# A change to a kernel

A Trainium2 kernel in Tile. Each change is traced through the code before it is run; then its result is given, and at the end why.

## The inputs

From the reference program:

~~~python
D_MODEL = 1024
BATCH = 1
SEQ = 512
DEPTH = 2
MEM_TOKENS = 256
N_BRANCH = 4
BRANCH_DIM = 512
CONV_DIM = 512
CONV_WIDTH = 3
DSA_HEADS = 8
DSA_HEAD_DIM = 64
IDX_HEADS = 8
IDX_DIM = 64
TOPK_MAX = 256
Q_BLOCK = 128
HG_HEADS = 4
HG_DK = 128
HG_DV = 128
HG_CHUNK = 64
MEM_HEADS = 4
MEM_HEAD_DIM = 128
ROPE_THETA = 500000.0
ROT_DIM = DSA_HEAD_DIM // 4
FFN_DIM = ((8 * D_MODEL // 3 + 255) // 256) * 256
EPS = 1e-6
SPLIT_SIZES = (CONV_DIM, CONV_DIM, CONV_DIM,
               DSA_HEADS * DSA_HEAD_DIM, DSA_HEAD_DIM, DSA_HEAD_DIM,
               IDX_HEADS * IDX_DIM, IDX_DIM, IDX_HEADS,
               HG_HEADS * HG_DK, HG_HEADS * HG_DK, HG_HEADS * HG_DV, HG_HEADS * HG_DV,
               MEM_HEADS * MEM_HEAD_DIM,
               N_BRANCH * D_MODEL)
IN_COLS = sum(SPLIT_SIZES)
kernel_name = 'hybrid_gated_conv_dsa_hgrn2_mem'
_drawn_inputs = setup_inputs
def setup_inputs(seed: int = 0) -> dict:
    key = jax.random.key(seed)
    ks = jax.random.split(key, 20)
    f32 = jnp.float32
    def nrm(k, shape, scale):
        return jax.random.normal(k, shape, f32) * scale
    def gain(k, shape):
        return 1.0 + 0.02 * jax.random.normal(k, shape, f32)
    return {
        'x': nrm(ks[0], (BATCH, SEQ, D_MODEL), 1.0),
        'mem': nrm(ks[1], (BATCH, MEM_TOKENS, D_MODEL), 1.0),
        'positions': jnp.broadcast_to(jnp.arange(SEQ, dtype=jnp.int32), (BATCH, SEQ)),
        'norm_mix': gain(ks[2], (DEPTH, D_MODEL)),
        'w_in': nrm(ks[3], (DEPTH, D_MODEL, IN_COLS), D_MODEL ** -0.5),
        'conv_w': nrm(ks[4], (DEPTH, CONV_WIDTH, CONV_DIM), CONV_WIDTH ** -0.5),
        'dsa_q_norm': gain(ks[5], (DEPTH, DSA_HEAD_DIM)),
        'dsa_k_norm': gain(ks[6], (DEPTH, DSA_HEAD_DIM)),
        'hgrn_lower_bounds': nrm(ks[7], (DEPTH, HG_HEADS * HG_DK), 0.5),
        'hgrn_out_norm': gain(ks[8], (DEPTH, HG_DV)),
        'mem_norm': gain(ks[9], (D_MODEL,)),
        'mem_w_kv': nrm(ks[10], (DEPTH, D_MODEL, 2 * MEM_HEADS * MEM_HEAD_DIM), D_MODEL ** -0.5),
        'mem_q_norm': gain(ks[11], (DEPTH, MEM_HEAD_DIM)),
        'mem_k_norm': gain(ks[12], (DEPTH, MEM_HEAD_DIM)),
        'w_lift': nrm(ks[13], (DEPTH, N_BRANCH, BRANCH_DIM, D_MODEL), BRANCH_DIM ** -0.5),
        'w_out': nrm(ks[14], (DEPTH, D_MODEL, D_MODEL), D_MODEL ** -0.5),
        'norm_ffn': gain(ks[15], (DEPTH, D_MODEL)),
        'ffn_w_up': nrm(ks[16], (DEPTH, D_MODEL, 2 * FFN_DIM), D_MODEL ** -0.5),
        'ffn_w_down': nrm(ks[17], (DEPTH, FFN_DIM, D_MODEL), FFN_DIM ** -0.5),
    }
def setup_inputs(seed=0):
    import zlib
    import numpy as np
    out = dict(_drawn_inputs(seed))
    spreads = {}
    factors = {'dsa_q_norm': 8.0,
     'dsa_k_norm': 8.0,
     'hgrn_lower_bounds': 4.192,
     'hgrn_out_norm': 5.98,
     'mem_norm': 8.0,
     'mem_q_norm': 8.0,
     'mem_k_norm': 8.0,
     'norm_ffn': 2.704}
    for name, (base, spread) in spreads.items():
        noise = np.random.default_rng([zlib.crc32(name.encode()), seed]).standard_normal(out[name].shape)
        drawn = base * np.exp(spread * noise) if base else spread * noise
        out[name] = __import__('jax').numpy.asarray(drawn.astype(out[name].dtype))
    for name, factor in factors.items():
        out[name] = (out[name] * factor).astype(out[name].dtype)
    return out
~~~

## The kernel

This version passes the check below. Parts that the changes do not touch are left out, as marked.

~~~python
import math
from contextlib import ExitStack
from itertools import chain, cycle
import numpy as np
import concourse.bass as bass
import concourse.tile as tile
from concourse import mybir
from concourse.masks import make_identity
from concourse._compat import with_exitstack
F32 = mybir.dt.float32
F32R = mybir.dt.float32r
I32 = mybir.dt.int32
# ... lines 13 to 17 left out
P = 128
S = 512
NT = S // P
D = 1024
KD = D // P
DEPTH = 2
MEM = 256
HD = 64
ROT = 16
# ... lines 27 to 32 left out
C_AX, C_AB, C_AC, C_DQ, C_DK, C_IQ, C_IK = 0, 512, 1024, 1536, 2048, 2176, 2688
C_GQ, C_GF, C_GI, C_GG, C_MQ, C_GATE = 2760, 3272, 3784, 4296, 4808, 5320
# ... lines 35 to 60 left out
def hybrid_trunk(ctx: ExitStack, tc: tile.TileContext, x, mem, positions, norm_mix, w_in, conv_w,
# ... lines 62 to 67 left out
    state = ctx.enter_context(tc.tile_pool(name="state", bufs=1))
    wpool = ctx.enter_context(tc.tile_pool(name="weights", bufs=2))
# ... lines 70 to 76 left out
                    at=lambda: pa.tile([P, 512], F32, name="at", bufs=AT_BUFS),
# ... lines 78 to 92 left out
    def A(dst, src, func, **kw):
        names = tables.get(func, ())
        name = table["set"] if table["set"] in names else next(iter(names), None)
        if name is not None and name != table["set"]:
            load = act.preload_act_table_set(name)
            for u in table["users"]:
                tc.add_manual_dep(load.ins, u.name, order, reason="table set")
            table.update(set=name, load=load.ins, users=[])
        i = act.activation(dst, src, func, **kw)
        if name is not None:
            tc.add_manual_dep(i.ins, table["load"].name, order, reason="table set")
            table["users"].append(i.ins)
        return i
# ... lines 106 to 140 left out
    ps = tr_ps()
    for _ in range(WARM):
        pe.matmul(ps[:, :P], ones_d, ones_d, start=True, stop=True)
    rows_m = sp.tile([KD, P], F32, name="rows_m")
# ... lines 145 to 160 left out
    prm_m = consts.tile([P, KD], F32, name="prm_m")
# ... lines 162 to 164 left out
        ps = at_ps()
# ... lines 166 to 170 left out
    def g_mix(l, c):
        return prm[:, l * KD + c:l * KD + c + 1]
    def g_ffn(l, c):
        return prm[:, 16 + l * KD + c:16 + l * KD + c + 1]
# ... lines 175 to 181 left out
    gq_b, gk_b = [], []
    for l in range(DEPTH):
        a = sp.tile([P, HD], F32, name=f"gq_raw{l}")
        nc.gpsimd.dma_start(a, bass.AP(tensor=dsa_q_norm.tensor, offset=dsa_q_norm.offset + l * HD,
                                       ap=[[0, P], [1, HD]]))
        g = consts.tile([P, HD], F32, name=f"gq{l}")
        dve.tensor_scalar(g, a, HD ** -0.5, None, op0=OP.mult)
        gq_b.append(g)
        b = consts.tile([P, HD], F32, name=f"gk{l}")
        nc.gpsimd.dma_start(b, bass.AP(tensor=dsa_k_norm.tensor, offset=dsa_k_norm.offset + l * HD,
                                       ap=[[0, P], [1, HD]]))
        gk_b.append(b)
    def rstd(dst, ms, y, a):
        A(y, ms, AF.Ln, bias=eps[:, 0:1])
        A(y, y, AF.Exp, scale=-0.5, bias=half[:, 0:1])
        i = A(a, y, AF.Square, scale=2.0)
# ... lines 198 to 204 left out
    def sigmoid(dst, z, e):
        A(e, z, AF.Abs)
        A(e, e, AF.Exp, scale=-1.0)
        A(e, e, AF.Ln, bias=one[:, 0:1])
# ... lines 209 to 213 left out
            raw = wpool.tile([P, 2048], F32, name="w_raw", bufs=RAW_BUFS)[:, :kt * n].rearrange("p (k n) -> p k n", n=n)
# ... lines 215 to 238 left out
        def tile(self, k, j):
            hi, lo = self.at(k)
            return hi[:, j * P:(j + 1) * P], lo[:, j * P:(j + 1) * P]
    def wchunk(src, kt, n):
        return Chunk(src, kt, n)
# ... lines 244 to 253 left out
    def tokens(w, a, t, ps, k0=0, kt=None):
        kt = w.kt if kt is None else kt
        for k in range(k0, k0 + w.kt):
            mm3(ps, pair(a, k, slice(t * P, (t + 1) * P)), w.at(k - k0), k == 0, k == kt - 1)
    def mm3(ps, a, b, first, last, go_on=False):
        ah, al = a
        bh, bl = b
        pe.matmul(ps, ah, bh, start=first, stop=False, skip_group_check=go_on)
        pe.matmul(ps, ah, bl, start=False, stop=False, skip_group_check=go_on)
        return pe.matmul(ps, al, bh, start=False, stop=last, skip_group_check=go_on)
    x_dram = nc.dram_tensor("x_spill", [P, KD, S], F32, kind="Internal").ap()
    kv_dram = [nc.dram_tensor(f"kv{l}", [P, 4, 2, 2, MEM], F32, kind="Internal").ap() for l in range(DEPTH)]
    def new_h():
        return (state.tile([P, KD, S], F32R, name="h_hi", bufs=1),
                state.tile([P, KD, S], F32R, name="h_lo", bufs=1))
    def h_chunk(h, ssq, c, gain, xs):
        hi, lo = (like(x[:, c, :], xs) for x in h)
        A(hi, xs, AF.Copy, scale=gain)
# ... lines 272 to 276 left out
    def square(ssq, c, xs):
        if c == 0:
            A(like(ssq, xs), xs, AF.Square)
        else:
            sq = state.tile([P, S], F32, name="sq", bufs=2)
            A(like(sq, xs), xs, AF.Square)
            dve.tensor_add(ssq, ssq, sq)
    def new_ssq():
        return state.tile([P, S], F32, name="ssq", bufs=1)
    def scratch512(n):
        return state.tile([P, S], F32, name="sq", bufs=2)[:, :n]
    def norm_feature(ssq):
        ps = tr_ps()
        pe.matmul(ps, ones_d, ssq, start=True, stop=True)
# ... lines 291 to 294 left out
        ps = tr_ps()
# ... lines 296 to 306 left out
    cos2 = consts.tile([P, NT, ROT], F32, name="cos2")
    sin2 = consts.tile([P, NT, ROT], F32, name="sin2")
    pos_i = sp.tile([NT, P], I32, name="pos_i")
    nc.gpsimd.dma_start(pos_i, positions.rearrange("b (c p) -> (b c) p", p=P))
    def rope_tables():
# ... lines 312 to 314 left out
        ps = tr_ps()
# ... lines 316 to 318 left out
        r = rp.tile([P, NT, ROT // 2], F32, name="r")
        ex = np.arange(0, ROT, 2, dtype=np.float32) / np.float32(ROT)
        freq = np.float32(1.0) / np.power(np.float32(ROPE_THETA), ex, dtype=np.float32)
        for j in range(ROT // 2):
            dve.tensor_scalar(r[:, :, j], pos, float(freq[j]), None, op0=OP.mult)
        r = r.rearrange("p a b -> p (a b)")
        def tt(name):
            return rp.tile([P, NT * ROT // 2], F32, name=name)
        def nearest(dst, src, scale):
            dve.tensor_scalar(dst, src, scale, None, op0=OP.mult)
            dve.tensor_scalar(dst, dst, 1.5 * 2.0 ** 23, None, op0=OP.add)
            dve.tensor_scalar(dst, dst, -1.5 * 2.0 ** 23, None, op0=OP.add)
        n, q, qa, y2, sn, cs, t1 = (tt(f"rope{i}") for i in range(7))
# ... lines 332 to 348 left out
        for d, u, v, op in ((sin2, sn, cs, OP.add), (cos2, cs, sn, OP.subtract)):
# ... lines 350 to 352 left out
            for hf in range(2):
                dve.tensor_copy(d[:, :, hf * 8:hf * 8 + 8], y2.rearrange("p (a b) -> p a b", b=ROT // 2))
# ... lines 355 to 358 left out
    mt = (sp.tile([P, KD, MEM], F32R, name="mt_hi"), sp.tile([P, KD, MEM], F32R, name="mt_lo"))
    mem_r2, mem_r8 = small(8, name="mem_r2", bufs=1), small(8, name="mem_r8", bufs=1)
    def mem_in_T(cs):
        for c in cs:
# ... lines 363 to 369 left out
            first[f"mt{c}"] = A(mt[0][:, c, :], ps[:, :MEM], AF.Copy, scale=g_mem(c))
            dve.scalar_tensor_tensor(mt[1][:, c, :], ps[:, :MEM], g_mem(c), f(mt[0][:, c, :]),
                                     op0=OP.mult, op1=OP.subtract)
    def mem_begin():
        first["prm"] = parameters(prm_m, rows_m, KD)
        mem_in_T(range(KD // 2))
        ps = at_ps()
        for _ in range(FILL):
            behind(pe.matmul(ps[:, :P], ones_d, ones_d, start=True, stop=True), "turn")
    def mem_rest():
        with tc.high_priority(offset=AHEAD):
            mem_in_T(range(KD // 2, KD))
        for t in range(2):
            behind(A(mem_sq, mem_in[:, t, :], AF.Square, scale=D ** -0.5, accum_out=mem_ss[:, t:t + 1]), "mt7")
# ... lines 384 to 386 left out
        yield from ()
    norms = []
    def first_h():
        behind(parameters(prm, rows, n_rows), "mt7")
        yield
        rope_tables()
        yield
        yield
        xin = sp.tile([P, NT, D], F32, name="xin")
        for hf in range(2):
            behind(nc.sync.dma_start(xin[:, 2 * hf:2 * hf + 2, :],
                                     x[0, hf * 2 * P:(hf + 1) * 2 * P, :].rearrange("(t p) d -> p t d", p=P)), "load")
            if hf == 0:
                yield
        xs = small(NT, "xs", 1)
        r_t = small(NT, "rstd_t", 2)
        r_b = state.tile([P, S], F32, name="rstd", bufs=1)
        for t in range(NT):
            behind(A(mem_sq, xin[:, t, :], AF.Square, scale=D ** -0.5, accum_out=xs[:, t:t + 1]), "mt7")
        rstd_into(r_t, xs, small, NT)
        xc = sp.tile([P, KD, S], F32, name="xc")
        for c in range(KD):
# ... lines 409 to 415 left out
        yield
        ps = tr_ps()
        for t in range(NT):
            diag = sp.tile([P, P], F32, name="diag", bufs=2)
            dve.tensor_scalar(diag, ident, r_t[:, t:t + 1], float(P), op0=OP.mult, op1=OP.mult)
            pe.matmul(ps[:, t * P:(t + 1) * P], ones_h, diag, start=True, stop=True)
        A(r_b, ps, AF.Copy)
        norms.extend((r_t, r_b))
    def mem_kv(l):
        kv = sp.tile([P, 4, 2, 2, MEM], F32R, name="kv", bufs=1)
        for half in range(2):
            pss = [mm_ps() for _ in range(2)]
            for k0 in (0, 4):
                w = wchunk(mem_w_kv[l][k0 * P:(k0 + 4) * P, half * 512:(half + 1) * 512], 4, 512)
                for ks, _, _ in w.parts:
                    for t in range(2):
                        for k in ks:
                            first.setdefault("product", mm3(
                                pss[t], pair(mt, k0 + k, slice(t * P, (t + 1) * P)), w.at(k),
                                k0 + k == 0, k0 + k == KD - 1))
                if k0 == 0:
                    yield
            if half:
                for t in range(2):
                    ps = pss[t].rearrange("p (h d) -> p h d", d=P)
                    hi, lo = (kv[:, :, 1, e, t * P:(t + 1) * P] for e in range(2))
                    with tc.high_priority(offset=AHEAD):
                        A(hi, ps, AF.Copy, scale=mem_r[:, t:t + 1])
                        dve.scalar_tensor_tensor(lo, ps, mem_r[:, t:t + 1], f(hi), op0=OP.mult, op1=OP.subtract)
            else:
                kus = [sp.tile([P, 4, P], F32, name="ku", bufs=2) for _ in range(2)]
                ms, r = small(8), small(8, "mk_r", 2)
                for t, ku in enumerate(kus):
                    with tc.high_priority(offset=AHEAD):
                        A(ku.rearrange("p a b -> p (a b)"), pss[t], AF.Copy)
                for t, ku in enumerate(kus):
                    sq = scratch512(S).rearrange("p (a b) -> p a b", b=P)
                    A(sq, ku, AF.Square, scale=P ** -0.5)
                    dve.tensor_reduce(ms[:, 4 * t:4 * t + 4], sq, axis=AX.X, op=OP.add)
# ... lines 455 to 457 left out
                for t, ku in enumerate(kus):
                    dve.tensor_mul(ku, ku, r[:, 4 * t:4 * t + 4, None].to_broadcast([P, 4, P]))
                for q in range(2):
# ... lines 461 to 466 left out
                    A(hi, ps, AF.Copy, scale=col(68 + l))
                    dve.scalar_tensor_tensor(lo, ps, col(68 + l), f(hi), op0=OP.mult, op1=OP.subtract)
            nc.scalar.dma_start(kv_dram[l][:, :, half], f(kv[:, :, half]))
            yield
# ... lines 471 to 498 left out
    def mixer(l, h, norms, cm, cf):
        mix = cm.enter_context(tc.tile_pool(name="mix", bufs=1, side="right"))
        r_t, r_b = norms()
        r8_t = small(NT, name="r8_t", bufs=2)
        dve.tensor_scalar(r8_t, r_t, 8 ** -0.5, None, op0=OP.mult)
# ... lines 504 to 514 left out
        def lift(n, y, merged, last=None):
            def gates(m):
                gw = wchunk(w_in[l][:, C_GATE + n * D + m * P:C_GATE + n * D + (m + 2) * P], KD, 256)
                gs = [gate_tile()[:, :S] for _ in range(2)]
                for g, ps in zip(gs, features(gw, h, (0, 1))):
# ... lines 520 to 523 left out
                    else:
                        after(A(g, g, AF.Tanh, scale=0.5), n, m)
# ... lines 526 to 528 left out
            for m in range(0, KD, 2):
                if look:
                    gs, ahead = ahead, gates(m + 2) if m + 2 < KD else None
                else:
                    gs = gates(m)
                lw = wchunk(w_lift[l, n][:, m * P:(m + 2) * P], 4, 256)
# ... lines 535 to 547 left out
                yield
# ... lines 549 to 569 left out
        def conv_branch(y):
            for c2 in range(2):
                us = [gate_tile(), gate_tile()]
                w = wchunk(w_in[l][:, C_AX + c2 * 256:C_AX + (c2 + 1) * 256], KD, 256)
# ... lines 574 to 577 left out
                yield
                w = wchunk(w_in[l][:, C_AC + c2 * 256:C_AC + (c2 + 1) * 256], KD, 256)
                for j, ps in enumerate(features(w, h, (0, 1))):
# ... lines 581 to 585 left out
                    A(v, u[:, 0:S], AF.Copy, scale=g_conv(l, 0, c))
# ... lines 587 to 589 left out
                yield
                w = wchunk(w_in[l][:, C_AB + c2 * 256:C_AB + (c2 + 1) * 256], KD, 256)
                for j, ps in enumerate(features(w, h, (0, 1))):
# ... lines 593 to 597 left out
                yield
        def mem_branch(mp, y_m):
            r2 = small(NT, "r2", 1)
            dve.tensor_mul(r2, r_t, r_t)
            for q in range(2):
                w = wchunk(w_in[l][:, C_MQ + q * 256:C_MQ + (q + 1) * 256], KD, 256)
# ... lines 604 to 609 left out
                for j, pq in enumerate(features(w, h, (0, 1))):
                    qh = mp.tile([P, S], F32R, name="qg_hi", bufs=2)
                    ql = mp.tile([P, S], F32R, name="qg_lo", bufs=2)
                    sq = scratch512(S)
                    with tc.high_priority(offset=AHEAD):
                        A(qh, pq, AF.Copy, scale=col(66 + l))
                        A(sq, pq, AF.Square)
                        dve.scalar_tensor_tensor(ql, pq, col(66 + l), f(qh), op0=OP.mult, op1=OP.subtract)
                    pm = tr_ps()
                    for t in range(NT):
                        pe.matmul(pm[:, t:t + 1], sq[:, t * P:(t + 1) * P], ones_h[:, 0:1], start=True, stop=True)
# ... lines 621 to 623 left out
                    dve.scalar_tensor_tensor(rs, rs, P ** -0.5, r_t, op0=OP.mult, op1=OP.mult)
                    qgs.append((qh, ql))
                    rss.append(rs)
                yield
                for j in range(2):
                    hh, rs, k = 2 * q + j, rss[j], kvs[j]
                    v = mp.tile([P, 2, MEM], F32R, name="mv", bufs=MV_BUFS)
                    nc.sync.dma_start(f(v), kv_dram[l][:, hh, 1])
                    for hf in range(2):
# ... lines 633 to 642 left out
                        for i in range(2):
                            p = mp.tile([P, MEM], F32, name="mprob", bufs=MP_BUFS)
                            A(p, ps[:, i * MEM:(i + 1) * MEM], AF.Exp, bias=mx[:, i:i + 1],
                              scale=rs[:, 2 * hf + i:2 * hf + i + 1], accum_out=sm[:, i:i + 1])
                            prs.append(p)
                        dve.reciprocal(sm, sm)
                        pp = tr_ps()
                        for i, p in enumerate(prs):
                            dve.tensor_scalar(p, p, sm[:, i:i + 1], None, op0=OP.mult)
                            for b in range(2):
                                pe.transpose(pp[:, (2 * b + i) * P:(2 * b + i + 1) * P], p[:, b * P:(b + 1) * P], ident)
                        ph, pl = (mp.tile([P, 2, 2 * P], F32R, name=nm, bufs=1) for nm in ("mpt_hi", "mpt_lo"))
                        pp = pp.rearrange("p (a b) -> p a b", b=2 * P)
                        A(ph, pp, AF.Copy)
                        dve.tensor_sub(pl, pp, f(ph))
                        py = at_ps()[:, :2 * P]
                        for b in range(2):
                            d = slice(b * P, (b + 1) * P)
                            mm3(py, (v[:, 0, d], v[:, 1, d]), (ph[:, b, :], pl[:, b, :]), b == 0, b == 1)
                        d = slice(hf * 2 * P, (hf + 1) * 2 * P)
                        A(y_m[0][:, hh, d], py, AF.Copy)
                        dve.tensor_sub(y_m[1][:, hh, d], py, f(y_m[0][:, hh, d]))
                        yield
        def values(hv):
            ws = [wchunk(w_in[l][k0 * P:(k0 + 4) * P, C_GI:C_GI + 512], 4, 512) for k0 in (0, 4)]
            for t in range(NT):
                ps = mm_ps()
                for k in range(KD):
                    mm3(ps, pair(h, k, slice(t * P, (t + 1) * P)), ws[k // 4].at(k % 4), k == 0, k == KD - 1)
                A(hv[:, t, :], ps, AF.Copy, scale=r_t[:, t:t + 1])
            yield
        with pool_("dsa") as dp:
            qS = dp.tile([P, 8, S], F32R, name="qS")
            kS = (dp.tile([P, S], F32R, name="k_hi"), dp.tile([P, S], F32R, name="k_lo"))
            pool.memset(f(kS[1][HD:P, :]), 0.0)
            vt = dp.tile([P, NT, HD], F32, name="vt")
            biases = [causal_bias] + [dp.tile([P, (t + 1) * P], F32, name=f"bias{t}") for t in range(1, NT)]
            def dots(ps, q, k, hh, t, n):
                s = slice(t * P, (t + 1) * P)
                pe.matmul(ps, q[:, hh, s], k[0][:, :n], start=True, stop=False)
                pe.matmul(ps, q[:, hh, s], k[1][:, :n], start=False, stop=True)
            def attend(t, dp2, y_b):
                n = (t + 1) * P
                s = slice(t * P, (t + 1) * P)
                for q in range(2):
                    probs = []
                    for i in range(4):
                        ps = at_ps()[:, :n]
                        dots(ps, qS, kS, 4 * q + i, t, n)
                        p = dp2.tile([P, S], F32, name="prob", bufs=PR_BUFS)[:, :n]
                        mx, sm = small(1), small(1)
                        dve.tensor_tensor_reduce(out=p, in0=ps, in1=biases[t], scale=-1.0, scalar=-OFF * 4,
                                                 op0=OP.add, op1=OP.min, accum_out=mx)
                        A(p, p, AF.Exp, bias=mx, scale=-1.0, accum_out=sm)
                        dve.reciprocal(sm, sm)
                        A(p, p, AF.Copy, scale=sm)
                        probs.append(p)
                    pt = dp2.tile([P, NT, S], F32, name="pt", bufs=PT_BUFS)
                    for b in range(t + 1):
                        pp = tr_ps()
                        for e in range(2):
                            for i in range(2):
                                pe.transpose(pp[:, (2 * e + i) * P:(2 * e + i + 1) * P],
                                             probs[2 * i + e][:, b * P:(b + 1) * P], ident)
                        A(pt[:, b, :], pp, AF.Copy)
                    pv = tr_ps()[:, :2 * P]
                    for b in range(t + 1):
                        for e in range(2):
                            pe.matmul(pv[e * HD:(e + 1) * HD, :], vt[:, b, :], pt[:, b, e * 2 * P:(e + 1) * 2 * P],
                                      start=b == 0, stop=b == t)
                    pv = pv.rearrange("p (a b) -> p a b", b=P)
                    hi, lo = (y_b[x][:, 2 * q:2 * q + 2, s] for x in range(2))
                    A(hi, pv, AF.Copy)
                    dve.tensor_sub(lo, pv, f(hi))
                    yield
            with pool_("idx") as ip:
                iqS = ip.tile([P, 8, S], F32R, name="iqS")
                ikS = (ip.tile([P, S], F32R, name="ik_hi"), ip.tile([P, S], F32R, name="ik_lo"))
                pool.memset(f(ikS[1][HD:P, :]), 0.0)
                iw = ip.tile([P, NT, 8], F32, name="iw")
                def rope(u, heads, t):
# ... lines 724 to 738 stand in the diff
                    r = small(heads)
                    rstd_into(r, ms, small, heads)
                    dve.tensor_mul(u, u, r[:, :, None].to_broadcast([P, heads, HD]))
                    dve.tensor_mul(u, u, gain[:, None, :].to_broadcast([P, heads, HD]))
                def heads_T(dst, h0, u, heads, t):
                    ps = tr_ps()[:, :heads * HD]
                    for i in range(heads // 2):
                        pe.transpose(ps[:, i * P:(i + 1) * P], u[:, i * P:(i + 1) * P], ident)
                    ps = ps.rearrange("p (a b) -> p a b", b=P)
                    s = slice(t * P, (t + 1) * P)
                    for e in range(2):
                        d = dst[:, h0 + e:h0 + heads:2, s]
                        src = ps[e * HD:(e + 1) * HD]
# ... lines 752 to 758 stand in the diff
                    u = ip.tile([P, 2, HD], F32, name="twin", bufs=2)
                    A(u[:, 0, :], ps[:, c0:c0 + HD], AF.Copy, scale=r_t[:, t:t + 1])
                    if norm:
                        headnorm(u[:, 0:1], 1, gk_b[l])
                    rope(u[:, 0:1], 1, t)
                    dve.tensor_copy(u[:, 1, :], u[:, 0, :])
                    ps = tr_ps()[:, :P]
                    pe.transpose(ps, u.rearrange("p a b -> p (a b)"), ident)
                    s = slice(t * P, (t + 1) * P)
                    A(dst[0][:, s], ps, AF.Copy)
                    dve.tensor_sub(dst[1][0:HD, s], ps[0:HD], f(dst[0][0:HD, s]))
                def iq_part(ps, t, c0, heads, h0):
# ... lines 771 to 793 stand in the diff
                    for hh in range(8):
                        ps = at_ps()[:, :n]
                        dots(ps, iqS, ikS, hh, t, n)
                        rel = ip.tile([P, S], F32, name="rel", bufs=2)[:, :n]
                        A(rel, ps, AF.Relu, scale=HD ** -0.5)
                        if hh == 0:
                            dve.tensor_scalar(score, rel, iw[:, t, 0:1], 0.0, op0=OP.mult, op1=OP.add)
                        else:
                            dve.scalar_tensor_tensor(score, rel, iw[:, t, hh:hh + 1], score, op0=OP.mult,
                                                     op1=OP.add)
                    dve.copy_predicated(score[:, t * P:], future, neg.to_broadcast([P, P]))
                    yield
                    for i in range(TOPK // 8):
                        m8 = ip.tile([P, 8], F32, name="m8", bufs=2)
                        dve.max(m8, score)
                        dve.match_replace(score, m8, score, REPL)
                        if i % 4 == 3:
# ... lines 811 to 822 stand in the diff
                mix.tile([P, SPACER_R], F32, name="spacer_r")
                with pool_("memat", "left") as mp:
                    sel = chain(select(1), select(2), select(3))
                    script(EARLY[l], {"b": projections(), "c": conv_branch(y_a), "m": mem_branch(mp, y_m), "s": sel})
                mgp = cf.enter_context(pool_("mgp", "left"))
                merged = mgp.tile([P, KD, S], F32, name="merged")
                weave(lift(3, y_m, merged), sel, R1)
            y_b = new_y(mix2)
            hvs = cm.enter_context(ExitStack())
            hv = hvs.enter_context(pool_("hv", "left")).tile([P, NT, 512], F32, name="hv")
            with pool_("att", "left") as dp2:
                weave(chain(lift(0, y_a, merged), values(hv)), chain(*(attend(t, dp2, y_b) for t in range(NT))), R2)
        with pool_("hgrn") as hp:
            y_c = new_y(mix)
            chunk_mult = hp.tile([P, NT, P], F32, name="chunk_mult")
            pool.memset(chunk_mult, 1.0)
            pool.memset(chunk_mult[:, :, 0:1], 0.0)
            chunk_mult = chunk_mult.rearrange("p a b -> p (a b)")
            a_buf = []
            for i in range(2):
                a_i = hp.tile([P, NT, P], F32, name=f"a_intra{i}")
                pool.memset(a_i, 0.0)
                a_buf.append(a_i)
            def c3(ap):
                return ap.rearrange("p (a b) -> p a b", b=CH)
            def tmp(name, bufs=HB):
                return hp.tile([P, S], F32, name=name, bufs=bufs)
            ones_r = hp.tile([P, P], F32R, name="ones_r")
            dve.tensor_copy(ones_r, ones_h)
            zs = {}
            def logits():
                for q in range(2):
                    for nm, base in (("zf", C_GF), ("zq", C_GQ), ("zg", C_GG)):
                        w = wchunk(w_in[l][:, base + q * 256:base + (q + 1) * 256], KD, 256)
                        for j, ps in enumerate(features(w, h, (0, 1))):
                            z = zs[nm, 2 * q + j] = tmp(nm, 2)
                            with tc.high_priority(offset=AHEAD):
                                dve.tensor_mul(z, ps, r_b)
                        yield
            def head(hh):
                z, zq, zg = (zs[nm, hh] for nm in ("zf", "zq", "zg"))
                e, ls = tmp("e"), tmp("ls")
                A(e, z, AF.Abs)
                A(e, e, AF.Exp, scale=-1.0)
                c = slice(hh, hh + 1)
                if l == 0:
                    A(e, e, AF.Ln, bias=one[:, 0:1])
                else:
                    A(e, e, AF.Ln, scale=inv[:, c], bias=inv[:, c])
                dve.scalar_tensor_tensor(ls, z, 0.0, e, op0=OP.min, op1=OP.subtract)
                dve.tensor_sub(z, ls, z)
                if l:
                    A(e, ls, AF.Abs, bias=nllb[:, c])
                    A(e, e, AF.Exp, scale=-1.0)
                    A(e, e, AF.Ln, bias=one[:, 0:1])
                    dve.scalar_tensor_tensor(ls, ls, llb[:, c], e, op0=OP.max, op1=OP.add)
                cum = tmp("cum")
                dve.tensor_tensor_scan(cum, chunk_mult, ls, 0.0, op0=OP.mult, op1=OP.add)
                cum3 = c3(cum)
                ref = cum3[:, :, CH // 2 - 1:CH // 2]
                ends = cum3[:, :, CH - 1]
                to_end, to_mid, dl = small(NCH, "to_end", 2), small(NT, "to_mid", 2), small(NT, "dl", 2)
                pairs = "p (a e) -> p a e"
                dve.tensor_sub(to_end.rearrange(pairs, e=2), ends[:, 1::2][:, :, None].to_broadcast([P, NT, 2]),
                               ref[:, :, 0].rearrange(pairs, e=2))
                dve.tensor_sub(to_mid, ends[:, 0::2], ref[:, 0::2, 0])
                A(dl, ends[:, 1::2], AF.Exp)
                cmr = tmp("cmr")
                dve.tensor_sub(c3(cmr), cum3, ref.to_broadcast([P, NCH, CH]))
                dve.tensor_sub(z, z, cmr)
                ks = tmp("ks")
                dve.tensor_add(c3(ks), c3(z), to_end[:, :, None].to_broadcast([P, NCH, CH]))
                k_mid = hp.tile([P, NT, CH], F32, name="k_mid")
                dve.tensor_add(k_mid, c3(z)[:, 0::2], to_mid[:, :, None].to_broadcast([P, NT, CH]))
                q_mid = hp.tile([P, NT, CH], F32, name="q_mid")
                dve.tensor_sub(q_mid, cum3[:, 1::2], ends[:, 0::2][:, :, None].to_broadcast([P, NT, CH]))
                A(z, z, AF.Exp)
                A(ks, ks, AF.Exp)
                A(k_mid, k_mid, AF.Exp)
                A(cmr, cmr, AF.Exp)
                A(q_mid, q_mid, AF.Exp)
# ... lines 904 to 910 left out
                yield
# ... lines 912 to 963 left out
                yield
# ... lines 965 to 969 left out
        sx = (res.tile([P, KD // 2, 768], F32R, name="s_hi"), res.tile([P, KD // 2, 768], F32R, name="s_lo"))
        if last_layer:
            xr = res.tile([P, NT, D], F32, name="x_tok")
        else:
            x_feat = res.tile([P, KD, S], F32, name="x_tok")
            xr = x_feat.rearrange("p a b -> p (a b)").rearrange("p (t d) -> p t d", t=NT)
            for c in range(KD):
                nc.sync.dma_start(x_feat[:, c, :], x_dram[:, c, :])
        with pool_("outp") as op:
            mg = (op.tile([P, KD, S], F32R, name="mg_hi"), op.tile([P, KD, S], F32R, name="mg_lo"))
            xcs = {}
            def x_at(m):
                if not last_layer:
                    return x_feat[:, m, :]
                if m not in xcs:
                    xcs[m] = op.tile([P, S], F32, name="xc", bufs=3) if m < KD - 1 else xr[:, :, m * P:(m + 1) * P]
                    nc.sync.dma_start(xcs[m], like(x_dram[:, m, :], xcs[m]))
                return xcs[m]
            def last(m):
                A(mg[0][:, m, :], merged[:, m, :], AF.Copy, scale=0.5)
# ... lines 990 to 1000 left out
            def forms(m):
# ... lines 1002 to 1004 left out
                if last_layer and m < KD - 1:
# ... lines 1006 to 1012 left out
                A(u, x_at(c), AF.Copy, scale=g_ffn(l, c))
                A(like(v, x_at(m)), x_at(m), AF.Copy, scale=g_ffn(l, m))
# ... lines 1015 to 1024 left out
            residual(x_at, w_out[l], mg, KD, 256, None, None, None, done=forms)
        return h2, sx, ssq2, xr, merged, (lambda: turned(KD - 1)) if last_layer else (lambda: None)
    def residual(x_at, w2d, a, kt, cols, h2, ssq2, gain, spill=False, done=None):
        for m0 in range(0, KD, cols // P):
            ws = []
            k0 = 0
            per = 2048 // cols
            while k0 < kt:
                n = min(per, kt - k0)
                ws.append((k0, n, wchunk(w2d[k0 * P:(k0 + n) * P, m0 * P:m0 * P + cols], n, cols)))
                k0 += n
            pss = [mm_ps() for _ in range(cols // P)]
            for js in ([range(cols // P)] if m0 + cols // P < KD else [[j] for j in range(cols // P)]):
                for k0, n, w in ws:
# ... lines 1039 to 1049 left out
    def down_tokens(x_tok, w2d, a, kt, store):
        for c0 in range(0, D, 512):
            cols = slice(c0, c0 + 512)
            pss = [mm_ps() for _ in range(NT)]
            for k0 in range(0, kt, 4):
                n = min(4, kt - k0)
                w = wchunk(w2d[k0 * P:(k0 + n) * P, cols], n, 512)
# ... lines 1057 to 1098 left out
    def ffn(l, h, sx, ssq, xr, spare, late):
# ... lines 1100 to 1108 left out
        with tc.tile_pool(name="ffn", bufs=1) as fp:
# ... lines 1110 to 1121 left out
                    t = wpool.tile([P, 2048], F32, name="w_raw", bufs=RAW_BUFS)
# ... lines 1123 to 1129 left out
            def product(pss, form, parts, first, mid=None):
# ... lines 1131 to 1136 left out
                for i, (hi, lo) in enumerate(parts):
# ... lines 1138 to 1144 left out
            def turn_forms(tiles, t0, q):
# ... lines 1146 to 1156 left out
                for t, src in enumerate(tiles):
# ... lines 1158 to 1185 left out
            def turn(tiles, t0, q):
# ... lines 1187 to 1190 left out
                for t, src in enumerate(tiles):
# ... lines 1192 to 1249 left out
            def silu_mul(dst, src, t, other):
                return (A(dst, src, AF.Silu, scale=norm["r"][:, t:t + 1]),
# ... lines 1252 to 1281 left out
            def leave(dst, ps, n, sign=1.0):
                with hi_prio():
                    for t in range(2):
                        A(dst[t], ps[t][:, :n], AF.Copy, scale=sign)
# ... lines 1286 to 1293 left out
            def down_set(i, following):
                x = st["d", i]["X"]
                c0, c1 = st["d", i]["c"]
# ... lines 1297 to 1304 left out
                product(m, "A11", block(512).load(c0, 0).split(), True)
                flush()
                o = accs(next(turns))
                product(o, "A12", block(512).load(c0, 1).split(), True)
# ... lines 1309 to 1319 left out
                x.add(c0, 1)
# ... lines 1321 to 1395 left out
_INS = ['x', 'mem', 'positions', 'norm_mix', 'w_in', 'conv_w', 'dsa_q_norm', 'dsa_k_norm',
# ... lines 1397 to 1399 left out
def kernel(**inputs):
# ... lines 1401 to 1411 left out
    for i, (shape, dtype) in enumerate(_OUTS):
# ... lines 1413 to 1419 left out
~~~

## The check

Each version is built for the chip and then run in the instruction-level simulator with its race detector on. The run must end, and the outputs must be finite and agree with the reference within bounds. A version can fail by a data race, a semaphore race, a deadlock, NaN or inf, wrong values, a read of memory that it has not written, or a refusal by the build. The simulator fills memory that was never written with NaN and refuses most reads of bytes that still belong to an earlier tile. Tile gives a tile its slot at its first write; tiles of one tag take their slots in the order in which the code first writes them, while other ready work may be reordered; a deadlock over slots is found when the kernel is built. The race detector takes semaphore waits and drains, with what follows from them, as order. Queue order serves between TensorE's matmuls and transposes, except in the row-tile case below; on another engine it does not order a compute instruction's write after an earlier compute instruction's read, whatever the distance. It also counts as data races, when nothing orders them, two engines on one PSUM bank and 32-partition quadrant, reads included; two matmuls from different row tiles of one tiling mode into one bank and quadrant; and two Pool instructions in which different Q7 cores both read or both write the same 16 partitions, the cores being counted from each operand's start partition. A wait on an engine's compute instruction covers its earlier compute instructions. Most reads of SBUF or PSUM bytes last written under another tensor's name are refused, padding included.

## Change 1, to the kernel above

~~~diff
--- before.py
+++ after.py
@@ -724,15 +724,15 @@
                     v = u[:, :, 0:ROT]
                     c = cos2[:, t:t + 1, :].to_broadcast([P, heads, ROT])
                     s = sin2[:, t:t + 1, :].to_broadcast([P, heads, ROT])
-                    a = ip.tile([P, 4, ROT], F32, name="rope_a", bufs=2)[:, :heads]
-                    b = ip.tile([P, 4, ROT], F32, name="rope_b", bufs=2)[:, :heads]
+                    a = ip.tile([P, 6, ROT], F32, name="rope_a", bufs=2)[:, :heads]
+                    b = ip.tile([P, 6, ROT], F32, name="rope_b", bufs=2)[:, :heads]
                     dve.tensor_mul(a, v, c)
                     dve.tensor_mul(b, v, s)
                     hf = ROT // 2
                     dve.tensor_sub(v[:, :, 0:hf], a[:, :, 0:hf], b[:, :, hf:])
                     dve.tensor_add(v[:, :, hf:], a[:, :, hf:], b[:, :, 0:hf])
                 def headnorm(u, heads, gain):
-                    sq = ip.tile([P, 4, HD], F32, name="hn_sq", bufs=1)[:, :heads]
+                    sq = ip.tile([P, 6, HD], F32, name="hn_sq", bufs=1)[:, :heads]
                     A(sq, u, AF.Square, scale=HD ** -0.5)
                     ms = small(heads)
                     dve.tensor_reduce(ms, sq, axis=AX.X, op=OP.add)
@@ -752,7 +752,7 @@
                         A(d[0:HD], src, AF.Copy)
                         dve.tensor_sub(d[HD:P], src, f(d[0:HD]))
                 def unit(ps, t, c0, heads):
-                    u = ip.tile([P, 4, HD], F32, name="unit", bufs=3)[:, :heads]
+                    u = ip.tile([P, 6, HD], F32, name="unit", bufs=2)[:, :heads]
                     A(u.rearrange("p a b -> p (a b)"), ps[:, c0:c0 + heads * HD], AF.Copy, scale=r_t[:, t:t + 1])
                     return u
                 def twin(ps, t, c0, norm, dst):
@@ -771,23 +771,22 @@
                     u = unit(ps, t, c0, heads)
                     rope(u, heads, t)
                     heads_T(iqS, h0, u.rearrange("p a b -> p (a b)"), heads, t)
-                def c_kv(ps, t):
-                    A(vt[:, t, :], ps[:, 64:128], AF.Copy, scale=r_t[:, t:t + 1])
-                    twin(ps, t, 0, True, kS)
-                    iq_part(ps, t, 128, 2, 0)
-                def c_iq(ps, t):
-                    iq_part(ps, t, 0, 4, 2)
+                def q_part(ps, t, heads, h0):
+                    u = unit(ps, t, 0, heads)
+                    headnorm(u, heads, gq_b[l])
+                    rope(u, heads, t)
+                    heads_T(qS, h0, u.rearrange("p a b -> p (a b)"), heads, t)
+                def c_first(ps, t):
+                    q_part(ps, t, 6, 0)
+                def c_middle(ps, t):
+                    A(vt[:, t, :], ps[:, 192:256], AF.Copy, scale=r_t[:, t:t + 1])
+                    twin(ps, t, 128, True, kS)
+                    iq_part(ps, t, 256, 2, 0)
+                    q_part(ps, t, 2, 6)
                 def c_last(ps, t):
-                    A(iw[:, t, :], ps[:, 192:200], AF.Copy, scale=r8_t[:, t:t + 1])
-                    iq_part(ps, t, 0, 2, 6)
-                    twin(ps, t, 128, False, ikS)
-                def c_q(q):
-                    def go(ps, t):
-                        u = unit(ps, t, 0, 4)
-                        headnorm(u, 4, gq_b[l])
-                        rope(u, 4, t)
-                        heads_T(qS, 4 * q, u.rearrange("p a b -> p (a b)"), 4, t)
-                    return go
+                    A(iw[:, t, :], ps[:, 448:456], AF.Copy, scale=r8_t[:, t:t + 1])
+                    iq_part(ps, t, 0, 6, 2)
+                    twin(ps, t, 384, False, ikS)
                 def select(t):
                     n = (t + 1) * P
                     score = ip.tile([P, S], F32, name="score", bufs=1)[:, :n]
@@ -811,12 +810,12 @@
                             yield
                     dve.tensor_scalar(biases[t], score, REPL, OFF, op0=OP.not_equal, op1=OP.mult)
                 def projections():
-                    for c0, n, handle in ((C_DK, 256, c_kv), (C_DK + 256, 256, c_iq), (C_DK + 512, 200, c_last),
-                                          (C_DQ, 256, c_q(0)), (C_DQ + 256, 256, c_q(1))):
-                        w = wchunk(w_in[l][:, c0:c0 + n], KD, n)
+                    for c0, n, handle in ((C_DQ + 384, 384, c_middle), (C_DQ + 768, 456, c_last), (C_DQ, 384, c_first)):
+                        ws = [wchunk(w_in[l][k * P:(k + 4) * P, c0:c0 + n], 4, n) for k in (0, 4)]
                         for t in range(NT):
                             ps = mm_ps()[:, :n]
-                            tokens(w, h, t, ps)
+                            for i, w in enumerate(ws):
+                                tokens(w, h, t, ps, 4 * i, KD)
                             handle(ps, t)
                         yield
                 y_m, y_a = new_y(mix2), new_y(mix)
~~~

### Trace

1. The diff, in order.
- Hunk 1: `rope_a`, `rope_b` and `hn_sq` go from 4 to 6 heads; bufs stay 2, 2 and 1.
- Hunk 2: `unit` goes from 4 to 6 heads and from 3 slots to 2.
- Hunk 3: `c_kv`, `c_iq`, `c_last` and `c_q` become `q_part`, `c_first`, `c_middle` and a new `c_last`, with new PSUM column offsets and head indices into `qS` and `iqS`.
- Hunk 4: `projections` runs three column groups instead of five, each with two weight chunks of 4 k-rows. Widths are 384, 456 and 384. There are three yields instead of five.

2. Space in "idx". One `rope` tile was 4·16·4 = 256 B and is now 384 B; two tags with two slots add 512 B. `hn_sq` goes from 1024 to 1536 B, adding 512 B. `unit` was 3·1024 = 3072 B and is now 2·1536 = 3072 B, adding nothing. Growth is 1024 B per partition, plus possibly a few bytes if `small(6)` opens a new tag. The total over all the pools cannot be formed, because many sizes are left out. The cut from 3 to 2 slots offsets the largest term, and a small risk remains.

3. Does every view fit its tile? `[:, :heads]` with heads 6, 2 or 1 fits in 6. In `unit`, `u.rearrange("p a b -> p (a b)")` on `[P, 6, HD]` or its first 2 heads is contiguous, with 384 or 128 elements. The source `ps[:, c0:c0 + heads * HD]` has the same count. In `rope`, `c` and `s` broadcast to `[P, heads, ROT]`, which matches `a` and `b`. In `headnorm`, `gain[:, None, :]` broadcasts over 6. These views agree.

4. Do the columns match the layout? The constants give dq at 1536..2047, dk at 2048..2111, dv at 2112..2175, iq at 2176..2687, ik at 2688..2751 and iw at 2752..2759; `C_GQ` is 2760.
- Group 1 starts at 1536 + 384 = 1920 and has 384 columns, up to 2303. Local 0..127 is dq heads 6 and 7, 128..191 is dk, 192..255 is dv, and 256..383 is iq heads 0 and 1. `c_middle` reads `ps[:, 192:256]` for `vt`, `twin(ps, t, 128, True, kS)`, `iq_part(ps, t, 256, 2, 0)` and `q_part(ps, t, 2, 6)` from column 0. All four match.
- Group 2 starts at 2304 and has 456 columns, up to 2759. Local 0..383 is iq heads 2..7, 384..447 is ik and 448..455 is iw. `iq_part(ps, t, 0, 6, 2)`, `twin(ps, t, 384, False, ikS)` and `ps[:, 448:456]` match.
- Group 3 is 1536..1919, dq heads 0..5, and `q_part(ps, t, 6, 0)` matches.
Every head is written once: `iqS` 0,1 then 2..7; `qS` 6,7 then 0..5.

5. `heads_T` with 6 heads. `tr_ps()[:, :384]` takes 1536 B, inside a 2 KiB bank. `for i in range(heads // 2)` makes three transposes, to columns 0, 128 and 256. Transpose i puts head 2i on partitions 0..63 and head 2i+1 on 64..127. With h0 = 0, `dst[:, h0 + e:h0 + heads:2, s]` gives 0,2,4 and 1,3,5. With h0 = 2 it gives 2,4,6 and 3,5,7; with h0 = 6 and heads 2 it gives 6 and 7. The source per e is 3 × 128 or 1 × 128, matching each destination. Each transpose has an SBUF input and `ident`, and writes disjoint columns; nothing accumulates, so the bit rules of the Trainium skill on PSUM lose no sum here.

6. The contraction. `ws` is built for k = 0 and k = 4 from rows `k * P:(k + 4) * P`, so 512 rows each with `kt` 4. The call is `tokens(w, h, t, ps, 4 * i, KD)`. For i = 0 the loop runs k = 0..3, `w.at(0..3)`, with start at k == 0 and stop never, since `kt - 1` is 7. For i = 1, k = 4..7 uses `w.at(k - k0)` = 0..3, start is false, and stop falls at k = 7. `mm3` sets start only on its first product and stop only on its third. The accumulation group therefore opens once and closes once in one bank. The next token tile calls `mm_ps()` again. Width 456 is 1824 B, one bank and below the 512-column limit.

7. Chunk capacity. The raw tile has 2048 elements and the view takes `kt * n`: 4·384 = 1536 and 4·456 = 1824 fit. The hi/lo split in `Chunk` is left out. The printed callers use 4 × 512 in `mem_kv` and `values`, and the new chunks have the same row count with fewer columns. Whether an odd width such as 456 upsets the split cannot be read; the earlier 200-wide group at least shows widths that are not a power of two.

8. Could holding two chunks across four token tiles starve a weight slot? `values` does exactly this shape: `ws = [wchunk(...) for k0 in (0, 4)]`, then four t each reading `ws[k // 4]`. It holds two 4 × 512 chunks, and its last reader comes before the yield. In `projections` the yield likewise follows all four t, so no projection chunk is live when another generator starts. The new demand is no larger in count or size. No slot cycle arises from the printed lines.

9. `unit` with two slots. In `c_middle`, `iq_part` writes `unit` and finishes it in `heads_T` before `q_part` writes the next. Code order never needs two live units to free one. For t = 0 the tiles are 0 and 1; t = 1 takes the slot of tile 0, whose last readers are its transposes. Those wait only on earlier vector and scalar work. `twin` has its own tag and two slots. The loss is overlap, with no cycle. `hn_sq` has one slot, and its read by `tensor_reduce` precedes the next `Square` by Tile's own dependency.

10. PSUM sharing. `ps` in `c_middle` is read by four ScalarE `Copy` calls (`vt`, `twin`, two `unit`), all one engine. The next matmul in that slot waits for these. `heads_T` has ScalarE read one half while VectorE reads `src`; for a given e, `tensor_sub` needs `d[0:HD]` from the copy. Between e = 0 and e = 1 the quadrants differ, and Tile serializes same-bank engine pairs in any case.

11. Does a consumer come before its producer in the new order? `select` needs `iqS`, `ikS` and `iw`. Before, they were complete after the third "b" step; now they are complete after the second, since groups 1 and 2 carry them. `qS` heads 0..5 come in the third step. `attend` is called after `script` and `weave`, so it reads complete data if at least three "b" steps run. Five were needed before, so an unchanged `EARLY` supplies them.

12. Fewer yields. If `EARLY[l]` names "b" five times, the fourth and fifth steps meet an exhausted generator. `script` and `EARLY` are left out, so whether it tolerates this is not visible. The fourth step now only runs the generator to its end, and no printed line shows a failure.

13. `small(6)` and `rstd_into(..., 6)`. The definition of `small` is left out, but sizes up to 8 are asked for by `small(8)` and `small(NCH, ...)`, so 6 is inside the range used.

14. Weighing. Columns, heads, start and stop flags, bank sizes and slot lifetimes all close. The riskiest new access is the 456-column group, with `iw` at 448..455; it closes on 2304 + 456 = 2760 = `C_GQ`. What remains is 1 KiB of SBUF growth and the unseen `script` and `Chunk` lines, neither of which shows a fault. The forecast is that the version passes.

Verdict before the run: it passes the check (chance of passing: 80 in 100).

### Result

The version passed the check.

## Why change 1 passed

A near version deadlocked:

~~~text
DeadlockException: Deadlock detected!
Tile w_hi_1188 (needed by I-1190, InstActivation from kernel.py::101) is waiting for a slot of tag 'w_hi' (without tag= or offset=, a tile's tag is its name) of pool 'weights' (bufs=4); all of that tag's slots are held by w_hi_976, w_hi_980, w_hi_986, w_hi_990.
Tile w_raw_1668 (needed by I-1669, InstDMACopy from kernel.py::219) is waiting for a slot of tag 'w_raw' (without tag= or offset=, a tile's tag is its name) of pool 'weights' (bufs=3); all of that tag's slots are held by w_raw_1186, w_raw_1550, w_raw_1658.
[cut]
~~~

From that version to this one:

~~~diff
--- before.py
+++ after.py
@@ -818,6 +818,4 @@
                                 tokens(w, h, t, ps, 4 * i, KD)
                             handle(ps, t)
-                            if t == 1:
-                                yield
                         yield
                 y_m, y_a = new_y(mix2), new_y(mix)
~~~

The change makes `projections` hold two weight chunks, `ws`, across all four token tiles. Each `tokens` call reads one of them, and the two calls for each `t` together read both. The danger is another generator of `script` taking weight tiles while they are live. Here `yield` stands after the `for t` loop, so every reader of both chunks is written before any other branch requests a chunk.

The near version adds `if t == 1:` and `yield` inside the loop. Its message has `w_hi_1188` waiting while all four `w_hi` slots are held by `w_hi_976`, `w_hi_980`, `w_hi_986` and `w_hi_990`. The spacing suggests two parts for each of two chunks, likely the two in `ws`; the split in `Chunk` is left out. Their readers for `t` = 2 and 3 are then written behind the other branch's work. That work needs a fifth `w_hi` tile, while the later readers likely need a resource queued behind it, such as a PSUM slot. `w_raw` is full too, with three tiles. The printed part of the message does not say what the later readers wait for.

The deciding rule is given by the check and shown by the message: tiles of one tag are first written in code order, and a cycle over slots is refused while building. The near version gives no program, so nothing of it reaches a chip.

The trace in hindsight. The forecast was right. Step 8 decided it: "no projection chunk is live when another generator starts" is what the near version's added `yield` breaks. Step 12 is false where it says "the fourth and fifth steps meet an exhausted generator": the fourth resumes a generator suspended at its third `yield`, as the same step then says. The result settles the doubts of steps 2, 7 and 12: the 1024 B growth fits, width 456 suits `Chunk`, and the shorter generator is tolerated. Those three rested on left-out lines, as did the range of `small` in step 13.

To carry over. When a change makes a generator hold several weight chunks across a loop, check that no `yield` to another user of the same tags falls between the chunks' first write and last read, and count the tag's slots against the parts held.
